# A change to a kernel

A Trainium2 kernel in Tile. Each change is traced through the code before it is run; then its result is given, and at the end why.

## The inputs

From the reference program:

~~~python
D_MODEL = 2048
BATCH = 1
SEQ = 256
DEPTH = 1
CHUNK = 64
GLA_HEADS = 4
GLA_V = D_MODEL // 2
GLA_DV = GLA_V // GLA_HEADS
GLA_DK = GLA_DV // 2
GLA_QK = GLA_HEADS * GLA_DK
GLA_LOWRANK = 16
GLA_TAU = 16.0
CONV_WIDTH = D_MODEL // 2
CONV_K = 3
D_FF = 11 * D_MODEL // 4
EPS = 1e-6
SPLITS = (GLA_QK, GLA_QK, GLA_V, GLA_V, GLA_LOWRANK,
          CONV_WIDTH, CONV_WIDTH, CONV_WIDTH, D_MODEL, D_MODEL)
N_IN = sum(SPLITS)
kernel_name = "hybrid_gla_shortconv_convffn_adaln"
_drawn_inputs = setup_inputs
def setup_inputs(seed: int = 0) -> dict:
    key = jax.random.key(seed)
    ks = jax.random.split(key, 16)
    nrm = lambda k, shape, scale: jax.random.normal(k, shape, jnp.float32) * scale
    return {
        "x": nrm(ks[0], (BATCH, SEQ, D_MODEL), 1.0),
        "c": nrm(ks[1], (BATCH, D_MODEL), 1.0),
        "w_ada": nrm(ks[2], (DEPTH, D_MODEL, 6 * D_MODEL), 0.5 * D_MODEL ** -0.5),
        "b_ada": nrm(ks[3], (DEPTH, 6 * D_MODEL), 0.01),
        "norm_g": 1.0 + nrm(ks[4], (DEPTH, 4, D_MODEL), 0.05),
        "w_in": nrm(ks[5], (DEPTH, D_MODEL, N_IN), D_MODEL ** -0.5),
        "w_a2": nrm(ks[6], (DEPTH, GLA_LOWRANK, GLA_QK), GLA_LOWRANK ** -0.5),
        "b_a2": nrm(ks[7], (DEPTH, GLA_QK), 0.1),
        "gla_norm_g": 1.0 + nrm(ks[8], (DEPTH, GLA_DV), 0.05),
        "w_out_gla": nrm(ks[9], (DEPTH, GLA_V, D_MODEL), GLA_V ** -0.5),
        "conv_mix_w": nrm(ks[10], (DEPTH, CONV_K, CONV_WIDTH), 0.5),
        "w_out_conv": nrm(ks[11], (DEPTH, CONV_WIDTH, D_MODEL), CONV_WIDTH ** -0.5),
        "w_o": nrm(ks[12], (DEPTH, D_MODEL, D_MODEL), D_MODEL ** -0.5),
        "w_up": nrm(ks[13], (DEPTH, D_MODEL, 2 * D_FF), D_MODEL ** -0.5),
        "ffn_conv_w": nrm(ks[14], (DEPTH, CONV_K, D_FF), 0.5),
        "w_down": nrm(ks[15], (DEPTH, D_FF, D_MODEL), D_FF ** -0.5),
    }
def setup_inputs(seed=0):
    import zlib
    import numpy as np
    out = dict(_drawn_inputs(seed))
    spreads = {}
    factors = {'b_ada': 3.39, 'b_a2': 7.13, 'gla_norm_g': 7.474}
    for name, (base, spread) in spreads.items():
        noise = np.random.default_rng([zlib.crc32(name.encode()), seed]).standard_normal(out[name].shape)
        drawn = base * np.exp(spread * noise) if base else spread * noise
        out[name] = __import__('jax').numpy.asarray(drawn.astype(out[name].dtype))
    for name, factor in factors.items():
        out[name] = (out[name] * factor).astype(out[name].dtype)
    return out
~~~

## The kernel

This version passes the check below.

~~~python
from contextlib import ExitStack
import concourse.bass as bass
import concourse.tile as tile
from concourse import mybir
from concourse.masks import make_identity, make_lower_triangular
from concourse._compat import with_exitstack
F32 = mybir.dt.float32
F32R = mybir.dt.float32r
AF = mybir.ActivationFunctionType
ALU = mybir.AluOpType
AX = mybir.AxisListType
PSUM = bass.MemoryType.PSUM
P = 128
T = 256
D = 2048
KD = D // P
H = 4
DK = 128
DV = 256
LR = 16
CW = 1024
FF = 5632
NFF = FF // P
EPS = 1e-6
TAU = 16.0
KT = 2
NC = 512
C_Q, C_K, C_V, C_R, C_LR = 0, 512, 1024, 2048, 3072
C_CB, C_CC, C_CX = 3088, 4112, 5136
C_GA, C_GB = 6160, 8208
RAW_BUFS, SPLIT_BUFS = 6, 3
LOOK_SPLIT, LOOK_DMA = 3, 7
T1 = 4
LAG = 4
HOLD = 3
KEEP = 1
SLICES = [(0, 4), (4, 8), (8, 12), (12, 16)]
BURST, SPARE, AFTER, DELAY = 0, 3, 1, 2
ON_PE = {(0, k) for k in (9, 11, 13)}
@with_exitstack
def hybrid_layer(ctx, tc, x, c, w_ada, b_ada, norm_g, w_in, w_a2, b_a2, gla_norm_g,
                 w_out_gla, conv_mix_w, w_out_conv, w_o, w_up, ffn_conv_w, w_down, out):
    nc = tc.nc
    pool = ctx.enter_context(tc.tile_pool(name="sb", bufs=1))
    psum = ctx.enter_context(tc.tile_pool(name="ps", bufs=1, space=PSUM))
    count = [0]
    def sb(shape, tag, bufs=1, dt=F32):
        count[0] += 1
        return pool.tile(list(shape), dt, tag=tag, bufs=bufs, name=f"{tag}_{count[0]}")
    def mm_banks():
        count[0] += 1
        return psum.tile([P, 2, 512], F32, tag="mm", bufs=3, name=f"mm_{count[0]}")
    def sm_bank():
        count[0] += 1
        return psum.tile([P, 512], F32, tag="sm", bufs=2, name=f"sm_{count[0]}")
    def t2(cols=512):
        return sb([P, cols], "t2", 4)
    def t1(cols=T):
        return sb([P, cols], "t1", T1)
    def f(ap):
        return ap.bitcast(F32)
    ident = sb([P, P], "ident")
    make_identity(nc, ident)
    ones = sb([P, P], "ones")
    nc.vector.memset(ones, 1.0)
    eps = sb([P, 1], "eps")
    nc.vector.memset(eps, EPS)
    tri = sb([P, P], "tri")
    make_lower_triangular(nc, tri, 1.0, diag=False)
    nc.gpsimd.memset(tri[64:128, 0:64], 0.0)
    sel = sb([P, 32], "sel")
    nc.vector.reduce_sum(sel, ident.rearrange("p (q m) -> p m q", q=4), axis=AX.X)
    sel2 = sb([P, 2, 32], "sel2")
    nc.gpsimd.memset(sel2, 0.0)
    for i in range(2):
        nc.vector.tensor_copy(sel2[64 * i:64 * i + 64, i, :], sel[64 * i:64 * i + 64, :])
    x_tok = sb([P, 2, D], "XF")
    v_c = t2(P)
    nc.sync.dma_start(v_c[0:16, :], c.rearrange("b (r p) -> (b r) p", p=P))
    for s in range(2):
        nc.sync.dma_start(x_tok[:, s, :], x[0, s * P:(s + 1) * P, :])
    v_1 = t2(P)
    nc.scalar.dma_start(v_1[0:96, :], b_ada.rearrange("l (r p) -> (l r) p", p=P))
    v_2 = t2(P)
    nc.scalar.dma_start(v_2[0:64, :], norm_g.rearrange("l n (r p) -> (l n r) p", p=P))
    nc.scalar.dma_start(v_2[64:88, :], conv_mix_w.rearrange("l k (r p) -> (l k r) p", p=P))
    nc.scalar.dma_start(v_2[88:90, :], gla_norm_g.rearrange("l (r p) -> (l r) p", p=P))
    def to_cols(src, rows, tag):
        ps = sm_bank()
        nc.tensor.transpose(ps[:, 0:rows], src, ident[0:rows, 0:rows])
        t = sb([P, rows], tag)
        nc.vector.tensor_copy(t, ps[:, 0:rows])
        return t
    c_col = to_cols(v_c[0:16, :], 16, "ccol")
    sil = sb([P, KD], "sil")
    nc.scalar.activation(sil, c_col, AF.Sigmoid)
    nc.vector.tensor_mul(sil, sil, c_col)
    b_col = to_cols(v_1[0:96, :], 96, "bcol")
    p_col = to_cols(v_2[0:90, :], 90, "pcol")
    ng = lambda i: p_col[:, 16 * i:16 * (i + 1)]
    cw = lambda k, j: p_col[:, 64 + 8 * k + j:64 + 8 * k + j + 1]
    gln = lambda i: p_col[:, 88 + i:89 + i]
    f_col = sb([P, 132], "fcol")
    w_lr_raw = sb([P, KD, LR], "lrraw")
    w_a2b = sb([2 * LR + 1, 512], "wa2")
    fw = lambda k, j: f_col[:, NFF * k + j:NFF * k + j + 1]
    def rstd(src, n):
        r = sb([P, 2], "rs2", 2)
        nc.scalar.activation(r, src, AF.Sqrt, scale=1.0 / n, bias=eps)
        nc.vector.reciprocal(r, r)
        ps = sm_bank()
        for s in range(2):
            dg = t1(P)
            nc.vector.tensor_scalar_mul(dg, ident, r[:, s:s + 1])
            nc.tensor.matmul(ps[:, s * P:(s + 1) * P], ones, dg, start=True, stop=True)
        return ps[:, 0:T]
    def warm(func):
        nc.scalar.activation(sb([P, 1], "warm", 2), eps, func)
    def over(row, n):
        return row.rearrange("p (o t) -> p o t", o=1).to_broadcast([P, n, T])
    ssq = sb([P, 2], "ssq")
    for s in range(2):
        junk = sb([P, D], "g8", 5)
        nc.scalar.activation(junk, x_tok[:, s, :], AF.Square, accum_out=ssq[:, s:s + 1])
    r0 = sb([P, 2], "r0")
    xn = sb([P, KD, T], "B")
    for s in range(2):
        r = r0[:, s:s + 1]
        nc.scalar.activation(r, ssq[:, s:s + 1], AF.Sqrt, scale=1.0 / D, bias=eps)
        nc.vector.reciprocal(r, r)
        xt = sb([P, D], "g8", 5)
        nc.vector.tensor_scalar_mul(xt, x_tok[:, s, :], r)
        for q in range(4):
            ps = sm_bank()
            for a in range(4):
                nc.tensor.transpose(ps[:, a * P:(a + 1) * P], xt[:, (4 * q + a) * P:(4 * q + a + 1) * P], ident)
            nc.scalar.copy(xn[:, 4 * q:4 * q + 4, s * P:(s + 1) * P], ps.rearrange("p (a t) -> p a t", a=4))
    h_hi = sb([P, KD, T + 2], "H1", 1, F32R)
    h_lo = sb([P, KD, T], "H2", 1, F32R)
    mod1 = sb([P, 2, KD], "mod1")
    bmod1 = sb([P, 2, KD], "bmod1")
    nc.vector.tensor_copy(bmod1[:, 0, :], b_col[:, 0:16])
    nc.vector.tensor_scalar_add(bmod1[:, 1, :], b_col[:, 16:32], 1.0)
    acc_s, cols_s = {}, {}
    folded = []
    def fold(acc):
        n = acc.shape[-1]
        tr = sb([P, CW], "raw", RAW_BUFS)[:, 0:n]
        nc.vector.transpose(tr, acc)
        part = sb([P, 32], "fold", 4)[:, 0:n // 32]
        folded.append(nc.vector.reduce_sum(part, tr.rearrange("p (b j) -> p b j", j=32), axis=AX.X).ins)
        return part.rearrange("p (c r) -> p r c", r=4)
    def fold_cols(ps, part, first, last):
        for r in range(4):
            nc.tensor.matmul(ps[32 * r:32 * r + 32, 0:part.shape[-1]], sel, part[:, r, :],
                             start=first, stop=last, skip_group_check=True)
    def sum_cols(s, lhs, rhs):
        a, b = SLICES[s]
        n = b - a
        first = s not in cols_s
        if first:
            cols_s[s] = sm_bank()
        for j in range(2):
            for q in range(n):
                nc.tensor.matmul(cols_s[s][:, n * j + q:n * j + q + 1], lhs[:, j, q * P:(q + 1) * P], rhs,
                                 start=first and j == 0 and q == 0, stop=False, skip_group_check=True)
    def make_h(s):
        with tc.high_priority():
            make_h_(s)
    def make_h_(s):
        a, b = SLICES[s]
        n = b - a
        first = s not in cols_s
        ps = sm_bank() if first else cols_s.pop(s)
        fold_cols(ps, acc_s.pop(s), first, True)
        m = mod1[:, :, a:b]
        nc.vector.tensor_add(m, ps[:, 0:2 * n].rearrange("p (j q) -> p j q", j=2), bmod1[:, :, a:b])
        nc.vector.tensor_mul(m[:, 1, :], m[:, 1, :], ng(0)[:, a:b])
        for k in range(a, b):
            scale, bias = mod1[:, 1, k:k + 1], mod1[:, 0, k:k + 1]
            h = t1()
            if s == 0:
                nc.scalar.activation(h_hi[:, k, 0:T], xn[:, k, :], AF.Identity, scale=scale, bias=bias)
                nc.vector.tensor_scalar(h, xn[:, k, :], scale, bias, op0=ALU.mult, op1=ALU.add)
            else:
                nc.scalar.activation(h, xn[:, k, :], AF.Identity, scale=scale, bias=bias)
                nc.scalar.copy(h_hi[:, k, 0:T], h)
            sub = nc.vector.tensor_sub(h_lo[:, k, :], h, f(h_hi[:, k, 0:T]))
            if k == 1:
                folded.append(sub.ins)
    class Chunk:
        def __init__(self, group, k0):
            self.g, self.k0 = group, k0
        def dma(self):
            g = self.g
            self.raw = sb([P, KT, NC], "raw", RAW_BUFS)
            r = g.row0 + self.k0 * P
            nc.sync.dma_start(
                self.raw, g.w[r:r + KT * P, g.n0:g.n0 + NC].rearrange("(t p) n -> p t n", p=P))
        def split(self):
            self.hi = sb([P, KT, NC], "whi", SPLIT_BUFS, F32R)
            nc.scalar.copy(self.hi, self.raw)
            self.lo = sb([P, KT, NC], "wlo", SPLIT_BUFS, F32R)
            nc.vector.tensor_sub(self.lo, self.raw, f(self.hi))
        def mm(self):
            self.g.mm(self)
    class Feat:
        def __init__(self, w, n0, kts, hi, lo, post, row0=0, pair=True, cols=T, segs=None, per=4, apart=False):
            self.w, self.n0, self.kts, self.hi, self.lo = w, n0, kts, hi, lo
            self.post, self.row0, self.pair, self.cols = post, row0, pair, cols
            self.segs, self.per, self.apart = segs or [(0, kts)], per, apart
        def chunks(self):
            return [Chunk(self, k) for k in range(0, self.kts, KT)]
        def mm(self, ch):
            seg = [i for i, (a, b) in enumerate(self.segs) if a <= ch.k0 < b][0]
            first, last = ch.k0 == self.segs[seg][0], ch.k0 + KT == self.segs[seg][1]
            if first:
                self.ps = [mm_banks() for _ in range(1 if self.pair and not self.apart else 2)]
            for j in range(4):
                if self.apart:
                    dst = self.ps[j // 2][:, 0, (j % 2) * T:(j % 2 + 1) * T]
                elif self.pair:
                    dst = self.ps[0][:, j // 2, (j % 2) * T:(j % 2 + 1) * T]
                else:
                    dst = self.ps[j // 2][:, j % 2, 0:self.cols]
                first_in_bank = first and (j % 2 == 0 or not self.pair)
                for t in range(KT):
                    k = ch.k0 + t
                    n = slice(j * P, (j + 1) * P)
                    end = last and t == KT - 1
                    for i, (w, m, cols) in enumerate((
                        (ch.hi, self.hi, self.cols), (ch.hi, self.lo, T), (ch.lo, self.hi, self.cols))):
                        nc.tensor.matmul(
                            dst[:, 0:cols], w[:, t, n], m(k, cols),
                            start=first_in_bank and t == 0 and i == 0, stop=end and i == 2,
                            skip_group_check=True)
                if last and (not self.pair or self.apart) and j % 2:
                    ps = self.ps[j // 2]
                    self.post(j - 1, tiles(ps[:, 0, :]) if self.apart else ps)
            if last and self.pair and not self.apart:
                v = self.ps[0].rearrange("p b (a t) -> p (b a) t", a=2)
                for j in range(0, 4, self.per):
                    if len(self.segs) > 1:
                        self.post(j, v[:, j:j + self.per, :], seg)
                    else:
                        self.post(j, v[:, j:j + self.per, :])
    class Tok:
        def __init__(self, w, n0, kts, hi, lo, post, row0=0, segs=None, tail=False):
            self.w, self.n0, self.kts, self.hi, self.lo = w, n0, kts, hi, lo
            self.post, self.row0, self.tail = post, row0, tail
            self.segs = segs or [(0, kts)]
            self.held = []
        def chunks(self):
            return [Chunk(self, k) for k in range(0, self.kts, KT)]
        def mm(self, ch):
            seg = [i for i, (a, b) in enumerate(self.segs) if a <= ch.k0 < b][0]
            first, last = ch.k0 == self.segs[seg][0], ch.k0 + KT == self.segs[seg][1]
            if first:
                self.ps = mm_banks()
                self.out = [mm_banks()[:, 0, :] if self.tail and s else self.ps[:, s, :] for s in range(2)]
            self.held.append((ch, first, last))
            if self.tail and self.kts - HOLD * KT <= ch.k0 and not last:
                return
            for s in range(2):
                for c, first, last in self.held:
                    for t in range(KT):
                        k = c.k0 + t
                        for i, (m, w) in enumerate(((self.hi, c.hi), (self.hi, c.lo), (self.lo, c.hi))):
                            nc.tensor.matmul(
                                self.out[s], m(k, T)[:, s * P:(s + 1) * P], w[:, t, :],
                                start=first and t == 0 and i == 0,
                                stop=last and t == KT - 1 and i == 2)
                if last and self.tail:
                    self.post(s, self.out[s])
            self.held = []
            if last and not self.tail:
                if len(self.segs) > 1:
                    self.post(self.ps, seg)
                else:
                    self.post(self.ps)
    class Gemv:
        def __init__(self, mod, half, k, done):
            self.c0, self.k, self.done = mod * D + half * CW, k, done
            self.state = None
        def dma(self):
            self.raw = sb([P, CW], "raw", RAW_BUFS)
            nc.sync.dma_start(self.raw, w_ada[0, self.k * P:(self.k + 1) * P, self.c0:self.c0 + CW])
        def split(self):
            if self.k == 0:
                gemv_acc[self.c0] = sb([P, CW], "acc", 1)
                nc.vector.tensor_scalar_mul(gemv_acc[self.c0], self.raw, sil[:, 0:1])
            else:
                a = gemv_acc[self.c0]
                nc.vector.scalar_tensor_tensor(
                    a, self.raw, sil[:, self.k:self.k + 1], a, op0=ALU.mult, op1=ALU.add)
            if self.k == KD - 1:
                self.done(gemv_acc.pop(self.c0))
        def mm(self):
            pass
    class Ada:
        def __init__(self, s, k):
            self.s, self.k = s, k
            a, b = SLICES[s]
            self.c0, self.n = a * P, (b - a) * P
        def dma(self):
            self.raw = sb([P, 2, self.n], "raw", RAW_BUFS)
            for j in range(2):
                nc.sync.dma_start(self.raw[:, j, :], w_ada[0, self.k * P:(self.k + 1) * P,
                                                           j * D + self.c0:j * D + self.c0 + self.n])
        def split(self):
            s, k = self.s, self.k
            if (s, k) not in ON_PE:
                sc = sil[:, k:k + 1]
                if s not in acc_s:
                    acc_s[s] = sb([P, 2, self.n], "c4", 2)
                    nc.vector.tensor_scalar_mul(acc_s[s], self.raw, sc)
                else:
                    a = acc_s[s]
                    nc.vector.scalar_tensor_tensor(a, self.raw, sc, a, op0=ALU.mult, op1=ALU.add)
            if k == KD - 1:
                with tc.high_priority():
                    acc_s[s] = fold(acc_s[s].rearrange("p j n -> p (j n)"))
        def mm(self):
            s = self.s
            if (s, self.k) in ON_PE:
                sum_cols(s, self.raw, sil[:, self.k:self.k + 1])
            if self.k == KD - 1:
                hooks.setdefault(pos[2] + (DELAY if s else 0), []).append(lambda: make_h(s))
    def run_all(g):
        for _ in g:
            pass
    gemv_acc = {}
    stream = []
    hooks = {}
    pos = [0, 0, 0]
    def pump(n_mm, look_dma=LOOK_DMA, each=None):
        for _ in range(n_mm):
            i = pos[2]
            ch = stream[i]
            while pos[0] < min(len(stream), i + 1 + look_dma) and pos[0] < pos[1] + RAW_BUFS:
                stream[pos[0]].dma()
                pos[0] += 1
            while pos[1] < min(len(stream), i + 1 + LOOK_SPLIT, KD + 1 if i < KD else len(stream)):
                if pos[1] >= pos[0]:
                    stream[pos[0]].dma()
                    pos[0] += 1
                if KD <= pos[1] < KD + AFTER:
                    with tc.issue_after(folded[min(pos[1] - KD, 1)]):
                        stream[pos[1]].split()
                else:
                    stream[pos[1]].split()
                pos[1] += 1
            stream[i].mm()
            for g in hooks.pop(i, ()):
                g()
            pos[2] += 1
            if each and isinstance(ch, Chunk):
                each()
    hh = lambda k, n: h_hi[:, k, 0:n]
    hl = lambda k, n: h_lo[:, k, 0:n]
    win = w_in[0]
    cc_t = {}
    yb = {}
    def post_cc(g):
        def post(j, v):
            cc_t[g] = sb([P, 2, 4, T], "g8", 5)
            nc.scalar.copy(cc_t[g][:, 0], v)
        return post
    def conv(dst, pt, w):
        for a in range(2):
            nc.scalar.mul(dst[:, a, :], pt[:, a, 0:T], w(0, a))
            for i in (1, 2):
                nc.vector.scalar_tensor_tensor(dst[:, a, :], pt[:, a, i:T + i], w(i, a), dst[:, a, :],
                                               op0=ALU.mult, op1=ALU.add)
    def padded():
        pt = sb([P, 2, T + 2], "pt", 2)
        nc.gpsimd.memset(pt[:, :, 0:2], 0.0)
        return pt
    def post_cx(g):
        def post(j, v):
            pt = padded()
            nc.vector.tensor_mul(pt[:, :, 2:], v, cc_t[g][:, 0, j:j + 2, :])
            conv(cc_t[g][:, 1, j:j + 2, :], pt, lambda i, a: cw(i, 4 * g + j + a))
        return post
    def split_pair(hi, lo, src):
        copy = nc.scalar.copy(hi, src)
        nc.vector.tensor_sub(lo, src, f(hi))
        return copy.ins
    def tiles(t, n=2):
        return t.rearrange("p (a t) -> p a t", a=n)
    def post_cb(g):
        def post(j, v):
            if not yb:
                yb["t"] = sb([P, 2, 8, T], "B", 1, F32R)
            t = tiles(t2())
            nc.vector.tensor_mul(t, v, cc_t[g][:, 1, j:j + 2, :])
            k = 4 * g + j
            split_pair(yb["t"][:, 0, k:k + 2, :], yb["t"][:, 1, k:k + 2, :], t)
        return post
    gb_t, ga_t = {}, {}
    def gather(d, ps, seg, scale=None):
        if seg == 0:
            if scale is None:
                nc.scalar.copy(d, ps)
            else:
                nc.scalar.mul(d, ps, scale)
        elif scale is None:
            nc.vector.tensor_add(d, ps, d)
        else:
            nc.vector.scalar_tensor_tensor(d, ps, scale, d, op0=ALU.mult, op1=ALU.add)
    def post_gb(g):
        def post(j, v, seg=0):
            if not gb_t:
                gb_t["t"] = sb([P, KD, T], "A")
            gather(gb_t["t"][:, 4 * g + j:4 * g + j + 4, :], v, seg)
        return post
    def post_yb(g):
        def post(j, v):
            u = gb_t["t"][:, 4 * g + j:4 * g + j + 4, :]
            nc.vector.tensor_mul(u, v, u)
        return post
    qk, vt, sr, og = {}, {}, {}, {}
    def post_q(j, v, seg):
        if not qk:
            qk["t"] = sb([P, 2, 1024], "g8", 5)
        gather(tiles(qk["t"][:, 0], 4), v, seg, DK ** -0.5)
    def post_k(ps, seg):
        gather(qk["t"][:, 1].rearrange("p (s n) -> p s n", s=2), ps, seg)
    def post_v(g):
        def post(ps, seg):
            if not vt:
                vt["t"] = sb([P, 2, CW], "g8", 5)
            gather(vt["t"][:, :, g * 512:(g + 1) * 512], ps, seg)
        return post
    def post_r(g):
        def post(j, v, seg):
            if not sr:
                sr["t"] = sb([P, 8, T], "g8", 5)
            gather(sr["t"][:, 4 * g + j:4 * g + j + 4, :], v, seg)
        return post
    def gates():
        for g in range(4):
            d = gb_t["t"][:, 4 * g:4 * g + 4, :]
            nc.scalar.activation(d, d, AF.Sigmoid)
            yield
        for j in range(4):
            d = sr["t"][:, 2 * j:2 * j + 2, :]
            t = t2()
            tv = t.rearrange("p (a t) -> p a t", a=2)
            nc.scalar.activation(tv, d, AF.Sigmoid)
            nc.vector.tensor_mul(d, d, tv)
            yield
    def post_ga(g):
        def post(j, v):
            if not ga_t:
                ga_t["t"] = sb([P, KD, T], "B")
            nc.scalar.copy(ga_t["t"][:, 4 * g + j:4 * g + j + 4, :], v)
        return post
    dtot = sb([P, 16], "dtot")
    def gla_gates():
        yield from gates()
        w2 = sb([P, KD, 2 * LR], "t2", 4, F32R)
        nc.scalar.copy(w2[:, :, 0:LR], w_lr_raw)
        nc.vector.tensor_sub(w2[:, :, LR:], w_lr_raw, f(w2[:, :, 0:LR]))
        yield
        ps = sm_bank()
        for k in range(KD):
            nc.tensor.matmul(ps[0:2 * LR, 0:T], w2[:, k, :], hh(k, T), start=k == 0, stop=False, skip_group_check=True)
            nc.tensor.matmul(ps[0:LR, 0:T], w2[:, k, 0:LR], hl(k, T), start=False, stop=k == KD - 1,
                             skip_group_check=True)
            if k % 4 == 3:
                yield
        lrT = sb([2 * LR + 1, T], "t1", T1)
        nc.vector.memset(lrT[2 * LR:, :], 1.0)
        nc.vector.tensor_copy(lrT[0:2 * LR, :], ps[0:2 * LR, 0:T])
        yield
        ls = sb([P, 2, 512], "c4", 2)
        for s in range(2):
            z = sm_bank()
            nc.tensor.matmul(z, lrT[:, s * P:(s + 1) * P], w_a2b, start=True, stop=True)
            a = t2()
            nc.scalar.activation(a, z, AF.Abs)
            nc.scalar.activation(a, a, AF.Exp, scale=-1.0)
            nc.scalar.activation(a, a, AF.Ln, bias=1.0)
            nc.vector.scalar_tensor_tensor(ls[:, s, :], z, 0.0, a, op0=ALU.min, op1=ALU.subtract)
            yield
        yield
        kd = qk["t"][:, 1].rearrange("p (s d) -> p s d", s=2)
        for s in range(2):
            sx = sm_bank()
            nc.tensor.matmul(sx, tri, ls[:, s, :], start=True, stop=True)
            dec = t2()
            nc.scalar.activation(dec, sx, AF.Exp, scale=1.0 / TAU)
            nc.vector.tensor_mul(kd[:, s, :], kd[:, s, :], dec)
            yield
        parts_ = [fold(ls[:, s, :]) for s in range(2)]
        yield
        yield
        yield
        ps = sm_bank()
        for s in range(2):
            for i in range(2):
                c4 = 2 * s + i
                for r in range(4):
                    nc.tensor.matmul(ps[32 * r:32 * r + 32, 4 * c4:4 * c4 + 4], sel2[:, i, :], parts_[s][:, r, :],
                                     start=True, stop=True, skip_group_check=True)
        nc.scalar.activation(dtot, ps[:, 0:16], AF.Exp, scale=1.0 / TAU)
    def gla_heads():
        kd = qk["t"][:, 1].rearrange("p (s d) -> p s d", s=2)
        og["hi"] = sb([P, 8, T], "g8", 5, F32R)
        og["lo"] = sb([P, 8, T], "g8", 5, F32R)
        v = vt["t"]
        for h in range(H):
            S = sb([P, 4, DV], "c4", 2)
            kv = [sm_bank(), sm_bank()]
            for c4 in range(4):
                s, half = c4 // 2, c4 % 2
                rows = slice(64 * half, 64 * half + 64)
                nc.tensor.matmul(kv[half][:, s * DV:(s + 1) * DV], kd[rows, s, h * DK:(h + 1) * DK],
                                 v[rows, s, h * DV:(h + 1) * DV], start=True, stop=True)
            yield
            nc.scalar.copy(S[:, 0, :], kv[0][:, 0:DV])
            for c4 in range(1, 4):
                nc.vector.scalar_tensor_tensor(
                    S[:, c4, :], S[:, c4 - 1, :], dtot[:, 4 * c4 + h:4 * c4 + h + 1],
                    kv[c4 % 2][:, (c4 // 2) * DV:(c4 // 2 + 1) * DV], op0=ALU.mult, op1=ALU.add)
            yield
            yield
            po = sm_bank()
            qT = qk["t"][:, 0].rearrange("p (h t) -> p h t", h=4)[:, h, :]
            for dv in range(2):
                for c4 in range(4):
                    nc.tensor.matmul(po[:, dv * T + c4 * 64:dv * T + (c4 + 1) * 64],
                                     S[:, c4, dv * P:(dv + 1) * P], qT[:, c4 * 64:(c4 + 1) * 64],
                                     start=True, stop=True)
            sq = t2()
            nc.scalar.activation(sq, po, AF.Square)
            yield
            sum2 = t1()
            nc.vector.tensor_add(sum2, sq[:, 0:T], sq[:, T:2 * T])
            yield
            pm = sm_bank()
            nc.tensor.matmul(pm[:, 0:T], ones, sum2, start=True, stop=True)
            yield
            rs = t1()
            nc.scalar.activation(rs, pm[:, 0:T], AF.Sqrt, scale=1.0 / DV, bias=eps)
            nc.vector.reciprocal(rs, rs)
            yield
            o = t2()
            ov = o.rearrange("p (a t) -> p a t", a=2)
            nc.vector.tensor_mul(ov, po.rearrange("p (a t) -> p a t", a=2), over(rs, 2))
            for dv in range(2):
                nc.vector.scalar_tensor_tensor(ov[:, dv, :], ov[:, dv, :], gln(dv), sr["t"][:, 2 * h + dv, :],
                                               op0=ALU.mult, op1=ALU.mult)
            og["last"] = split_pair(og["hi"][:, 2 * h:2 * h + 2, :], og["lo"][:, 2 * h:2 * h + 2, :], ov)
            yield
    m_t, y_t = {}, {}
    gg1 = sb([P, KD], "gg1")
    def post_ya(g):
        def post(j, v):
            if not m_t:
                m_t["hi"] = sb([P, KD, T + 2], "H1", 1, F32R)
                m_t["lo"] = sb([P, KD, T], "H2", 1, F32R)
            k = 4 * g + j
            t = tiles(t2())
            nc.vector.tensor_mul(t, v, ga_t["t"][:, k:k + 2, :])
            nc.vector.tensor_add(t, t, gb_t["t"][:, k:k + 2, :])
            split_pair(m_t["hi"][:, k:k + 2, 0:T], m_t["lo"][:, k:k + 2, :], t)
        return post
    ys = sb([P, 2, 4], "ys")
    r1 = sb([P, 2], "r1")
    rows = {}
    def to_rows(name, cols, tag, bufs, after):
        ps = sm_bank()
        nc.tensor.transpose(ps[0:KD, 0:P], cols, ident)
        by = t1(P)
        nc.vector.tensor_copy(by[0:KD, :], ps[0:KD, 0:P])
        yield
        rows[name] = sb([P, D], tag, bufs)
        for q in range(4):
            ps = sm_bank()
            for j in range(4):
                nc.tensor.matmul(ps[:, j * P:(j + 1) * P], ident[0:KD, 4 * q + j:4 * q + j + 1].to_broadcast([KD, P]),
                                 by[0:KD, :], start=True, stop=True)
            with tc.issue_after(after):
                nc.scalar.copy(rows[name][:, 512 * q:512 * (q + 1)], ps)
            yield
    def post_y(i):
        n = slice(512 * i, 512 * (i + 1))
        def squares(s, ps):
            nc.scalar.activation(t2(), ps, AF.Square, accum_out=ys[:, s, i:i + 1])
        def post(ps):
            if not y_t:
                y_t["t"] = sb([P, 2, D], "A")
            for s in range(2):
                squares(s, ps[:, s, :])
            g = rows["g1"][:, n].rearrange("p (o n) -> p o n", o=1).to_broadcast([P, 2, 512])
            nc.vector.tensor_mul(y_t["t"][:, :, n], ps, g)
        def post_last(s, ps):
            with tc.high_priority():
                squares(s, ps)
                nc.vector.tensor_mul(y_t["t"][:, s, n], ps, rows["g1"][:, n])
                r = r1[:, s:s + 1]
                nc.vector.reduce_sum(r, ys[:, s, :], axis=AX.X)
                nc.scalar.activation(r, r, AF.Sqrt, scale=1.0 / D, bias=eps)
                nc.vector.reciprocal(r, r)
        return post_last if i == 3 else post
    s2 = sb([P, KD], "s2")
    sh2 = sb([P, KD], "sh2")
    def cols_of(dst, add, mul, mod, half):
        def done(acc):
            part = fold(acc)
            hooks.setdefault(pos[1] + LAG, []).append(lambda: cols(part))
        def cols(part):
            ps = sm_bank()
            fold_cols(ps, part, True, True)
            ks = slice(8 * half, 8 * half + 8)
            b = b_col[:, 16 * mod + 8 * half:16 * mod + 8 * half + 8]
            if add:
                nc.vector.scalar_tensor_tensor(dst[:, ks], ps[:, 0:8], add, b, op0=ALU.add, op1=ALU.add)
            else:
                nc.vector.tensor_add(dst[:, ks], ps[:, 0:8], b)
            if mul is not None:
                nc.vector.tensor_mul(dst[:, ks], dst[:, ks], mul[:, ks])
        return done
    gg2 = sb([P, KD], "gg2")
    gemvs = []
    for mod, dst, add, mul in ((2, gg1, None, ng(1)), (4, s2, 1.0, ng(2)), (3, sh2, None, None)):
        for half in range(2):
            d = cols_of(dst, add, mul, mod, half)
            gemvs += [Gemv(mod, half, k, d) for k in range(KD)]
    gemvs2 = []
    for half in range(2):
        d = cols_of(gg2, None, ng(3), 5, half)
        gemvs2 += [Gemv(5, half, k, d) for k in range(KD)]
    def merge(chunks, extra, every):
        got, n = [], 0.0
        for ch in chunks:
            got.append(ch)
            n += 1.0 / every
            while n >= 1.0 and extra:
                got.append(extra.pop(0))
                n -= 1.0
        return got
    early = [Feat(win, C_GB + 512 * i, KD, hh, hl, post_gb(i), segs=SLICES if i >= KEEP else None) for i in range(4)]
    early += [Feat(win, C_Q, KD, hh, hl, post_q, segs=SLICES), Tok(win, C_K, KD, hh, hl, post_k, segs=SLICES)]
    early += [Tok(win, C_V + 512 * i, KD, hh, hl, post_v(i), segs=SLICES) for i in range(2)]
    early += [Feat(win, C_R + 512 * i, KD, hh, hl, post_r(i), segs=SLICES) for i in range(2)]
    ech = [g.chunks() for g in early]
    stream += [Ada(0, k) for k in range(KD)]
    for s, (a, b) in enumerate(SLICES):
        part = [ch for g in ech for ch in g if a <= ch.k0 < b]
        nxt = [Ada(s + 1, k) for k in range(KD)] if s + 1 < len(SLICES) else []
        stream += part[:2] + nxt[:BURST]
        nxt = nxt[BURST:]
        stream += merge(part[2:], nxt, (len(part) - 2 - SPARE) / (KD - BURST))
        assert not nxt
    n_early = len(stream)
    late = []
    for g in (Feat(win, C_CC, KD, hh, hl, post_cc(0)), Feat(win, C_CX, KD, hh, hl, post_cx(0), per=2),
              Feat(win, C_CB, KD, hh, hl, post_cb(0), per=2),
              Feat(win, C_CC + 512, KD, hh, hl, post_cc(1)), Feat(win, C_CX + 512, KD, hh, hl, post_cx(1), per=2),
              Feat(win, C_CB + 512, KD, hh, hl, post_cb(1), per=2)):
        late += g.chunks()
    pre_to = late[-1]
    ybh = lambda k, n: yb["t"][:, 0, k, 0:n]
    ybl = lambda k, n: yb["t"][:, 1, k, 0:n]
    for i in range(4):
        late += Feat(w_out_conv[0], 512 * i, 8, ybh, ybl, post_yb(i)).chunks()
    gla_at = late[-1]
    for i in range(4):
        late += Feat(win, C_GA + 512 * i, KD, hh, hl, post_ga(i)).chunks()
    gla_to = late[-1]
    ogh = lambda k, n: og["hi"][:, k, 0:n]
    ogl = lambda k, n: og["lo"][:, k, 0:n]
    for i in range(4):
        late += Feat(w_out_gla[0], 512 * i, 8, ogh, ogl, post_ya(i), per=2).chunks()
    mh = lambda k, n: m_t["hi"][:, k, 0:n]
    ml = lambda k, n: m_t["lo"][:, k, 0:n]
    for i in range(4):
        late += Tok(w_o[0], 512 * i, KD, mh, ml, post_y(i), tail=i == 3).chunks()
    late = merge(late, gemvs, (len(late) - 8) / len(gemvs))
    assert not gemvs
    stream += late
    n_mixer = len(stream)
    xs = {}
    xh = lambda k, n: xs["hi"][:, k, 0:n]
    xl = lambda k, n: xs["lo"][:, k, 0:n]
    r2 = {}
    act = {}
    gl = {}
    def normed(ps):
        b = sb([P, 2], "bias", 4)
        nc.vector.reduce_sum(b, ps[:, :, T:T + 2], axis=AX.X)
        t = tiles(t2())
        nc.vector.tensor_mul(t, ps[:, :, 0:T], over(r2["t"], 2))
        return t, b
    def post_gate(g):
        def post(j, ps):
            if j == 0:
                gl[g] = sb([P, 4, T], "c4", 2)
            t, b = normed(ps)
            pt = padded()
            for a in range(2):
                nc.scalar.activation(pt[:, a, 2:], t[:, a, :], AF.Identity, bias=b[:, a:a + 1])
            cv = tiles(t2())
            conv(cv, pt, lambda i, a: fw(i, 4 * g + j + a))
            nc.scalar.activation(gl[g][:, j:j + 2, :], cv, AF.Gelu_apprx_tanh)
        return post
    def post_up(g):
        def post(j, ps):
            if j == 0:
                act[g] = sb([P, 2, 4, T], "g8", 5, F32R)
            t, b = normed(ps)
            for a in range(2):
                nc.vector.scalar_tensor_tensor(t[:, a, :], t[:, a, :], b[:, a:a + 1], gl[g][:, j + a, :],
                                               op0=ALU.add, op1=ALU.mult)
            split_pair(act[g][:, 0, j:j + 2, :], act[g][:, 1, j:j + 2, :], t)
        return post
    yp = {}
    zs = sb([P, 8], "zs")
    def post_down(part, i):
        n = slice(512 * i, 512 * (i + 1))
        def sums(s):
            d = yp["t"][:, s, n]
            j = t2()
            nc.scalar.activation(j, d, AF.Square, accum_out=zs[:, 4 * s + i:4 * s + i + 1])
            nc.vector.tensor_mul(d, d, rows["g2"][:, n])
        def post(ps):
            if not yp:
                yp["t"] = sb([P, 2, D], "A")
            d = yp["t"][:, :, n]
            if part == 0:
                nc.scalar.copy(d, ps)
            else:
                nc.vector.tensor_add(d, ps, d)
            if part == 2:
                for s in range(2):
                    sums(s)
        def post_last(s, ps):
            d = yp["t"][:, s, n]
            nc.vector.tensor_add(d, ps, d)
            sums(s)
            finish(s)
        return post_last if part == 2 and i == 3 else post
    z = sb([P, 2], "zr")
    def finish(s):
        nc.vector.reduce_sum(z[:, s:s + 1], zs[:, 4 * s:4 * s + 4], axis=AX.X)
        nc.scalar.activation(z[:, s:s + 1], z[:, s:s + 1], AF.Sqrt, scale=1.0 / D, bias=eps)
        nc.vector.reciprocal(z[:, s:s + 1], z[:, s:s + 1])
        o = sb([P, D], "g8", 5)
        for i in range(4):
            n = slice(512 * i, 512 * (i + 1))
            nc.vector.scalar_tensor_tensor(o[:, n], yp["t"][:, s, n], z[:, s:s + 1], x_tok[:, s, n],
                                           op0=ALU.mult, op1=ALU.add)
            (nc.sync if i % 2 else nc.scalar).dma_start(out[0, s * P:(s + 1) * P, n], o[:, n])
    ffn = []
    parts = ((0, 4), (4, 8), (8, 11))
    for part, (a, b) in enumerate(parts):
        for g in range(a, b):
            ffn += Feat(w_up[0], 512 * g, KD, xh, xl, post_gate(g), pair=False, cols=T + 2).chunks()
            ffn += Feat(w_up[0], FF + 512 * g, KD, xh, xl, post_up(g), pair=False, cols=T + 2).chunks()
        ah = lambda k, n, a=a: act[a + k // 4][:, 0, k % 4, 0:n]
        al = lambda k, n, a=a: act[a + k // 4][:, 1, k % 4, 0:n]
        for i in range(4):
            ffn += Tok(w_down[0], 512 * i, 4 * (b - a), ah, al, post_down(part, i), row0=a * 512,
                       tail=part == 2 and i == 3).chunks()
    g2_at = gemvs2[-1]
    stream += ffn[:16] + merge(ffn[16:], gemvs2, 6)
    assert not gemvs2
    bg = None
    def later_loads():
        v_3 = t2(2 * P)
        nc.sync.dma_start(
            v_3[0:66, :].rearrange("r (a p) -> r a p", p=P),
            ffn_conv_w.rearrange("l k (r p) -> (l k r) p", p=P).rearrange("(a r) p -> r a p", r=66),
        )
        nc.sync.dma_start(w_lr_raw, w_in[0, :, C_LR:C_LR + LR].rearrange("(t p) n -> p t n", p=P))
        for i in range(2):
            nc.sync.dma_start(w_a2b[i * LR:(i + 1) * LR, :], w_a2[0])
        nc.sync.dma_start(w_a2b[2 * LR:, :], b_a2)
        for a in range(2):
            ps = sm_bank()
            nc.tensor.transpose(ps[:, 0:66], v_3[0:66, a * P:(a + 1) * P], ident[0:66, 0:66])
            nc.vector.tensor_copy(f_col[:, 66 * a:66 * (a + 1)], ps[:, 0:66])
    def step_bg():
        if bg is not None:
            next(bg, None)
    pump(n_early - 16)
    later_loads()
    pump(16)
    bg = gla_gates()
    pump(stream.index(pre_to) + 1 - pos[2], each=step_bg)
    run_all(bg)
    bg = None
    pump(stream.index(gla_at) + 1 - pos[2])
    bg = gla_heads()
    pump(stream.index(gla_to) + 1 - pos[2], each=step_bg)
    run_all(bg)
    nc.scalar.activation(ga_t["t"], ga_t["t"], AF.Sigmoid)
    bg = None
    bg = to_rows("g1", gg1, "g8", 5, og["last"])
    pump(6, each=step_bg)
    run_all(bg)
    bg = None
    pump(n_mixer - 4 - pos[2])
    warm(AF.Sqrt)
    pump(4)
    ssq2 = sb([P, 2, 4], "ssq2")
    with tc.high_priority():
        xs["hi"] = sb([P, KD, T + 2], "H1", 1, F32R)
        xs["lo"] = sb([P, KD, T], "H2", 1, F32R)
        nc.vector.tensor_copy(xs["hi"][:, :, T], sh2)
        nc.vector.tensor_sub(xs["hi"][:, :, T + 1], sh2, f(xs["hi"][:, :, T]))
        for q in range(4):
            n = slice(512 * q, 512 * (q + 1))
            for s in range(2):
                nc.vector.scalar_tensor_tensor(x_tok[:, s, n], y_t["t"][:, s, n], r1[:, s:s + 1], x_tok[:, s, n],
                                               op0=ALU.mult, op1=ALU.add)
            for k in range(4 * q, 4 * q + 4, 2):
                ps = sm_bank()
                for a in range(2):
                    for s in range(2):
                        nc.tensor.transpose(ps[:, a * T + s * P:a * T + (s + 1) * P],
                                            x_tok[:, s, (k + a) * P:(k + a + 1) * P], ident)
                for a in range(2):
                    sc, x1 = s2[:, k + a:k + a + 1], ps[:, a * T:(a + 1) * T]
                    hi = xs["hi"][:, k + a, 0:T]
                    nc.scalar.mul(hi, x1, sc)
                    nc.vector.scalar_tensor_tensor(xs["lo"][:, k + a, :], x1, sc, f(hi),
                                                   op0=ALU.mult, op1=ALU.subtract)
    def norm2():
        for q in range(4):
            for s in range(2):
                nc.scalar.activation(t2(), x_tok[:, s, 512 * q:512 * (q + 1)], AF.Square,
                                     accum_out=ssq2[:, s, q:q + 1])
            yield
        ssqr = sb([P, 2], "ssqr")
        nc.vector.reduce_sum(ssqr, ssq2, axis=AX.X)
        yield
        with tc.high_priority():
            r2["t"] = sb([P, T], "rms", 1)
            nc.scalar.copy(r2["t"], rstd(ssqr, D))
    bg = norm2()
    pump(1)
    pump(6, each=step_bg)
    run_all(bg)
    bg = None
    pump(stream.index(g2_at) + 4 - pos[2])
    bg = to_rows("g2", gg2, "B", 1, og["last"])
    pump(6, each=step_bg)
    run_all(bg)
    bg = None
    pump(len(stream) - pos[2])
_INS = ["x", "c", "w_ada", "b_ada", "norm_g", "w_in", "w_a2", "b_a2", "gla_norm_g", "w_out_gla",
        "conv_mix_w", "w_out_conv", "w_o", "w_up", "ffn_conv_w", "w_down"]
def kernel(**inputs):
    import numpy as _np
    import concourse.bacc as _bacc
    from concourse.bass_utils import run_bass_kernel_spmd as _run
    nc = _bacc.Bacc("TRN2", target_bir_lowering=False, num_devices=1)
    arrays, args = {}, []
    for name in _INS:
        a = _np.ascontiguousarray(inputs[name])
        arrays[f"in_{name}_dram"] = a
        args.append(nc.dram_tensor(f"in_{name}_dram", a.shape, mybir.dt.from_np(a.dtype), kind="ExternalInput").ap())
    args.append(nc.dram_tensor("out_dram", (1, T, D), F32, kind="ExternalOutput").ap())
    with tile.TileContext(nc) as tc:
        hybrid_layer(tc, *args)
    r = _run(nc, [arrays], core_ids=[0])
    return r.results[0]["out_dram"]
~~~

## The check

Each version is built for the chip and then run in the instruction-level simulator with its race detector on. The run must end, and the outputs must be finite and agree with the reference within bounds. A version can fail by a data race, a semaphore race, a deadlock, NaN or inf, wrong values, a read of memory that it has not written, or a refusal by the build. The simulator fills memory that was never written with NaN and refuses most reads of bytes that still belong to an earlier tile. Tile gives a tile its slot at its first write; tiles of one tag take their slots in the order in which the code first writes them, while other ready work may be reordered; a deadlock over slots is found when the kernel is built.

## Change 1, to the kernel above

~~~diff
--- before.py
+++ after.py
@@ -28,9 +28,10 @@
 C_Q, C_K, C_V, C_R, C_LR = 0, 512, 1024, 2048, 3072
 C_CB, C_CC, C_CX = 3088, 4112, 5136
 C_GA, C_GB = 6160, 8208
-RAW_BUFS, SPLIT_BUFS = 6, 3
-LOOK_SPLIT, LOOK_DMA = 3, 7
+RAW_BUFS, SPLIT_BUFS = 5, 4
+LOOK_SPLIT, LOOK_DMA = 4, 8
 T1 = 4
+LEAD = 4
 LAG = 4
 HOLD = 3
 KEEP = 1
@@ -101,8 +102,6 @@
     cw = lambda k, j: p_col[:, 64 + 8 * k + j:64 + 8 * k + j + 1]
     gln = lambda i: p_col[:, 88 + i:89 + i]
     f_col = sb([P, 132], "fcol")
-    w_lr_raw = sb([P, KD, LR], "lrraw")
-    w_a2b = sb([2 * LR + 1, 512], "wa2")
     fw = lambda k, j: f_col[:, NFF * k + j:NFF * k + j + 1]
     def rstd(src, n):
         r = sb([P, 2], "rs2", 2)
@@ -362,9 +361,10 @@
     cc_t = {}
     yb = {}
     def post_cc(g):
-        def post(j, v):
-            cc_t[g] = sb([P, 2, 4, T], "g8", 5)
-            nc.scalar.copy(cc_t[g][:, 0], v)
+        def post(j, v, seg):
+            if seg == 0:
+                cc_t[g] = sb([P, 2, 4, T], "g8", 5)
+            gather(cc_t[g][:, 0], v, seg)
         return post
     def conv(dst, pt, w):
         for a in range(2):
@@ -433,32 +433,41 @@
             gather(vt["t"][:, :, g * 512:(g + 1) * 512], ps, seg)
         return post
     def post_r(g):
-        def post(j, v, seg):
+        def post(j, v):
             if not sr:
                 sr["t"] = sb([P, 8, T], "g8", 5)
-            gather(sr["t"][:, 4 * g + j:4 * g + j + 4, :], v, seg)
-        return post
-    def gates():
+            nc.scalar.copy(sr["t"][:, 4 * g + j:4 * g + j + 4, :], v)
+        return post
+    def sigmoids(t, done=lambda g: True):
         for g in range(4):
-            d = gb_t["t"][:, 4 * g:4 * g + 4, :]
+            while not done(g):
+                yield
+            d = t[:, 4 * g:4 * g + 4, :]
             nc.scalar.activation(d, d, AF.Sigmoid)
             yield
+    def silus(t):
         for j in range(4):
-            d = sr["t"][:, 2 * j:2 * j + 2, :]
-            t = t2()
-            tv = t.rearrange("p (a t) -> p a t", a=2)
-            nc.scalar.activation(tv, d, AF.Sigmoid)
-            nc.vector.tensor_mul(d, d, tv)
+            d = t[:, 2 * j:2 * j + 2, :]
+            g = tiles(t2())
+            nc.scalar.activation(g, d, AF.Sigmoid)
+            nc.vector.tensor_mul(d, d, g)
             yield
     def post_ga(g):
         def post(j, v):
             if not ga_t:
                 ga_t["t"] = sb([P, KD, T], "B")
             nc.scalar.copy(ga_t["t"][:, 4 * g + j:4 * g + j + 4, :], v)
+            ga_t["done"] = g + 1
         return post
     dtot = sb([P, 16], "dtot")
     def gla_gates():
-        yield from gates()
+        w_lr_raw = sb([P, KD, LR], "t1", T1)
+        w_a2b = sb([2 * LR + 1, 512], "t2", 4)
+        nc.sync.dma_start(w_lr_raw, w_in[0, :, C_LR:C_LR + LR].rearrange("(t p) n -> p t n", p=P))
+        for i in range(2):
+            nc.sync.dma_start(w_a2b[i * LR:(i + 1) * LR, :], w_a2[0])
+        nc.sync.dma_start(w_a2b[2 * LR:, :], b_a2)
+        yield from sigmoids(gb_t["t"])
         w2 = sb([P, KD, 2 * LR], "t2", 4, F32R)
         nc.scalar.copy(w2[:, :, 0:LR], w_lr_raw)
         nc.vector.tensor_sub(w2[:, :, LR:], w_lr_raw, f(w2[:, :, 0:LR]))
@@ -475,15 +484,20 @@
         nc.vector.tensor_copy(lrT[0:2 * LR, :], ps[0:2 * LR, 0:T])
         yield
         ls = sb([P, 2, 512], "c4", 2)
+        z, e = [], []
         for s in range(2):
-            z = sm_bank()
-            nc.tensor.matmul(z, lrT[:, s * P:(s + 1) * P], w_a2b, start=True, stop=True)
-            a = t2()
-            nc.scalar.activation(a, z, AF.Abs)
-            nc.scalar.activation(a, a, AF.Exp, scale=-1.0)
-            nc.scalar.activation(a, a, AF.Ln, bias=1.0)
-            nc.vector.scalar_tensor_tensor(ls[:, s, :], z, 0.0, a, op0=ALU.min, op1=ALU.subtract)
-            yield
+            z.append(sm_bank())
+            nc.tensor.matmul(z[s], lrT[:, s * P:(s + 1) * P], w_a2b, start=True, stop=True)
+            yield
+        for s in range(2):
+            e.append(t2())
+            nc.scalar.activation(e[s], z[s], AF.Abs)
+            nc.scalar.activation(e[s], e[s], AF.Exp, scale=-1.0)
+        yield
+        for s in range(2):
+            nc.scalar.activation(e[s], e[s], AF.Ln, bias=1.0)
+            nc.vector.scalar_tensor_tensor(ls[:, s, :], z[s], 0.0, e[s], op0=ALU.min, op1=ALU.subtract)
+        yield
         yield
         kd = qk["t"][:, 1].rearrange("p (s d) -> p s d", s=2)
         for s in range(2):
@@ -506,6 +520,7 @@
                                      start=True, stop=True, skip_group_check=True)
         nc.scalar.activation(dtot, ps[:, 0:16], AF.Exp, scale=1.0 / TAU)
     def gla_heads():
+        yield from silus(sr["t"])
         kd = qk["t"][:, 1].rearrange("p (s d) -> p s d", s=2)
         og["hi"] = sb([P, 8, T], "g8", 5, F32R)
         og["lo"] = sb([P, 8, T], "g8", 5, F32R)
@@ -645,29 +660,29 @@
     early = [Feat(win, C_GB + 512 * i, KD, hh, hl, post_gb(i), segs=SLICES if i >= KEEP else None) for i in range(4)]
     early += [Feat(win, C_Q, KD, hh, hl, post_q, segs=SLICES), Tok(win, C_K, KD, hh, hl, post_k, segs=SLICES)]
     early += [Tok(win, C_V + 512 * i, KD, hh, hl, post_v(i), segs=SLICES) for i in range(2)]
-    early += [Feat(win, C_R + 512 * i, KD, hh, hl, post_r(i), segs=SLICES) for i in range(2)]
+    early += [Feat(win, C_CC + 512 * i, KD, hh, hl, post_cc(i), segs=SLICES) for i in range(2)]
     ech = [g.chunks() for g in early]
     stream += [Ada(0, k) for k in range(KD)]
     for s, (a, b) in enumerate(SLICES):
         part = [ch for g in ech for ch in g if a <= ch.k0 < b]
-        nxt = [Ada(s + 1, k) for k in range(KD)] if s + 1 < len(SLICES) else []
+        if s + 1 == len(SLICES):
+            last_slice = part
+            break
+        nxt = [Ada(s + 1, k) for k in range(KD)]
         stream += part[:2] + nxt[:BURST]
         nxt = nxt[BURST:]
         stream += merge(part[2:], nxt, (len(part) - 2 - SPARE) / (KD - BURST))
         assert not nxt
-    n_early = len(stream)
     late = []
-    for g in (Feat(win, C_CC, KD, hh, hl, post_cc(0)), Feat(win, C_CX, KD, hh, hl, post_cx(0), per=2),
-              Feat(win, C_CB, KD, hh, hl, post_cb(0), per=2),
-              Feat(win, C_CC + 512, KD, hh, hl, post_cc(1)), Feat(win, C_CX + 512, KD, hh, hl, post_cx(1), per=2),
-              Feat(win, C_CB + 512, KD, hh, hl, post_cb(1), per=2)):
+    for g in (Feat(win, C_CX, KD, hh, hl, post_cx(0), per=2), Feat(win, C_CB, KD, hh, hl, post_cb(0), per=2),
+              Feat(win, C_CX + 512, KD, hh, hl, post_cx(1), per=2), Feat(win, C_CB + 512, KD, hh, hl, post_cb(1), per=2),
+              Feat(win, C_R, KD, hh, hl, post_r(0)), Feat(win, C_R + 512, KD, hh, hl, post_r(1))):
         late += g.chunks()
-    pre_to = late[-1]
+    gla_at = late[-1]
     ybh = lambda k, n: yb["t"][:, 0, k, 0:n]
     ybl = lambda k, n: yb["t"][:, 1, k, 0:n]
     for i in range(4):
         late += Feat(w_out_conv[0], 512 * i, 8, ybh, ybl, post_yb(i)).chunks()
-    gla_at = late[-1]
     for i in range(4):
         late += Feat(win, C_GA + 512 * i, KD, hh, hl, post_ga(i)).chunks()
     gla_to = late[-1]
@@ -679,7 +694,9 @@
     ml = lambda k, n: m_t["lo"][:, k, 0:n]
     for i in range(4):
         late += Tok(w_o[0], 512 * i, KD, mh, ml, post_y(i), tail=i == 3).chunks()
-    late = merge(late, gemvs, (len(late) - 8) / len(gemvs))
+    early_to = last_slice[-1]
+    late = last_slice + late
+    late = late[:LEAD] + merge(late[LEAD:], gemvs, (len(late) - LEAD - 8) / len(gemvs))
     assert not gemvs
     stream += late
     n_mixer = len(stream)
@@ -775,10 +792,6 @@
             v_3[0:66, :].rearrange("r (a p) -> r a p", p=P),
             ffn_conv_w.rearrange("l k (r p) -> (l k r) p", p=P).rearrange("(a r) p -> r a p", r=66),
         )
-        nc.sync.dma_start(w_lr_raw, w_in[0, :, C_LR:C_LR + LR].rearrange("(t p) n -> p t n", p=P))
-        for i in range(2):
-            nc.sync.dma_start(w_a2b[i * LR:(i + 1) * LR, :], w_a2[0])
-        nc.sync.dma_start(w_a2b[2 * LR:, :], b_a2)
         for a in range(2):
             ps = sm_bank()
             nc.tensor.transpose(ps[:, 0:66], v_3[0:66, a * P:(a + 1) * P], ident[0:66, 0:66])
@@ -786,19 +799,18 @@
     def step_bg():
         if bg is not None:
             next(bg, None)
-    pump(n_early - 16)
+    pump(stream.index(early_to) + 1 - 16)
     later_loads()
     pump(16)
     bg = gla_gates()
-    pump(stream.index(pre_to) + 1 - pos[2], each=step_bg)
+    pump(stream.index(gla_at) + 1 - pos[2], each=step_bg)
     run_all(bg)
-    bg = None
-    pump(stream.index(gla_at) + 1 - pos[2])
-    bg = gla_heads()
+    def gla_then_gates():
+        yield from gla_heads()
+        yield from sigmoids(ga_t["t"], lambda g: ga_t["done"] > g)
+    bg = gla_then_gates()
     pump(stream.index(gla_to) + 1 - pos[2], each=step_bg)
     run_all(bg)
-    nc.scalar.activation(ga_t["t"], ga_t["t"], AF.Sigmoid)
-    bg = None
     bg = to_rows("g1", gg1, "g8", 5, og["last"])
     pump(6, each=step_bg)
     run_all(bg)
~~~

### Trace

1. The diff in order.
 - Constants: raw goes from 6 slots to 5, whi and wlo from 3 to 4. `LOOK_SPLIT` becomes 4, `LOOK_DMA` 8, and `LEAD` is new.
 - Tags lrraw and wa2 disappear. `w_lr_raw` moves to t1 and `w_a2b` to t2, both loaded inside `gla_gates`.
 - `post_cc` becomes segmented and `post_r` unsegmented.
 - `gates` splits into `sigmoids` and `silus`; `post_ga` records `done`.
 - The `z` tiles (PSUM tag sm, 2 banks) now live together, beside `e` (t2).
 - `silus` opens `gla_heads`.
 - The CC groups move to `early`, the R groups to `late`; the last slice joins `late`, and the gemvs begin after 4 chunks.
 - The pump boundaries move, and the `ga_t` sigmoid becomes a background step.

2. Space, in bytes per partition. Large tags: XF 16384, t2 8192, t1 4096, g8 40960, B 16384, H1 16512, H2 16384, raw 5×4096=20480, acc 4096, c4 8192, whi and wlo 32768, pt 4160, A 16384, rms 1024. Together these are 206016. Small tags (ident, ones, tri, bcol, pcol, fcol, fold and the rest, each padded to 32) add about 4992, giving 211008. The Trainium skill's SBUF page gives 224 KiB less 16 KiB of scratch, about 212992. It fits with about 1.9 KiB left; growth over the old version is 1024. PSUM stays 3×2+2=8 banks.

3. Can five raw slots jam at the first fold? At i=11, pos[1]=15 and pos[0] runs to 20, so raws 15 to 19 are loading while 11 and 13 await `sum_cols`. Those two matmuls need only their own raw, `sil` and `cols_s[0]`, so they free their slots. `fold` then writes `tr` after raw 19: 16 to 19 hold four slots, and 15 is last read by the `scalar_tensor_tensor` just before. `tr` takes the fifth. Chunk 16's split is tied by `issue_after` to folded[0], which needs only `tr`. For later folds `pos[0] < pos[1] + RAW_BUFS` gives the same bound. No cycle forms.

4. Split slots: where no matmul is held back, at i the splits reach i+4, so up to five chunks against 4 slots. The fifth waits for `mm(i)`, which does not need it. The margin is that of 3 against a look-ahead of 3.

5. Is slice 3 of `h_hi` written before the last slice reads it? Each part has 20 chunks, and every=(20-2-3)/16=0.9375, so Ada(3,15) precedes the final 3 chunks. Its hook at +2 runs before `last_slice[0]`. Closed in program order, which Tile's dependencies follow.

6. g8, five slots: after junk and xt the order is qk, vt, cc0, cc1, sr, og hi, og lo, g1. At sr, five are live at most. The last CB post reads cc1 before the R chunks post, so og hi and og lo take the cc slots. g1 follows the heads, when qk, vt and sr are finished. `gather(cc_t[g][:, 0], v, seg)` gets [P,4,T] both sides; seg 0 copies and later ones add with one PSUM input. `post_r` receives `(j, v)` because its segs has length 1.

7. `w_lr_raw` [P,16,16] is 1024 bytes, exactly a t1 slot; `w_a2b` [33,512] is 2048, a t2 slot. Its rows 0-15, 16-31 and 32 are all loaded before the z matmul reads them. The t2 tiles live with it are w2 alone: the first `post_cb` comes at chunk c35, after `z[1]` at c31. Later, e[0], e[1] and a post tile make three of four. The t1 slot is released at w2.

8. Background steps: step n follows late chunk c(19+n), counted from the 20 chunks of the last slice. Step 5 writes w2, 6-9 run its matmuls, 10 writes lrT, 11 and 12 write z[0] and z[1], 13 does Abs/Exp, 14 Ln and the subtraction. Does a hook needing sm fall while both z are live? There are 164 late chunks and 96 gemvs; every=(164-4-8)/96=1.583. Gemv 16 follows c29, at late index 45, so its hook runs at 49. Indices 46, 48 and 49 are c30, c31 and c32. The hook therefore lands between steps 12 and 13, with both sm banks held: a third tile is wanted.

9. Following that to an end: `cols(part)` waits for a z release. That needs Abs, Exp, Ln and `scalar_tensor_tensor(ls...)`, which depend on z, t2 and c4, none on `cols` or on any later sm tile. Between hook and step 14 the ACT work also includes splits at index 54 (c35) and 55 (a gemv). c35's whi slot comes from c31, whose matmul precedes the hook. Nothing circles back, since other ready work may be reordered past the waiting `cols` work, so it costs a stall only.

10. The heads hold kv pairs and po with pm. A hook tile between them waits on kv or pm readers, which need no later sm tile; between po and pm it is transient and leaves a bank. po needs pm, but a hook in front of pm frees itself by its DVE read.

11. `sigmoids(ga_t["t"], ...)` is evaluated after 4+4×8=36 yields. Step 37 follows GA chunk 21, so `ga_t` exists with done=2. g2 is posted at step 40 and g3 at 48, each inside `mm` before `each()`. `run_all` finishes before `post_ya` reads `ga_t`. `gb_t` is sigmoided at steps 1-4, after all its segments at c19 and before `post_yb`. `sr` is complete at `gla_at`, before `silus`.

12. Tag B: xn ends with make_h(3), yb is read by w_out_conv before `post_ga` first writes. gg1 needs 32 gemvs, reached near c55; `to_rows` starts after c115. The last gemv leaves 8 chunks, so its hook at +4 is popped before sh2 is read.

13. Weighing: the riskiest new access is the `cols` tile at late index 49 while z[0] and z[1] hold both sm banks; it closes because `nc.vector.scalar_tensor_tensor(ls[:, s, :], z[s], 0.0, e[s], ...)` frees them without it. The narrow space margin is next. Values are the same sums regrouped. The forecast is a pass, with a slot deadlock as the main remaining risk.

Verdict before the run: it passes the check (chance of passing: 83 in 100).

### Result

The version passed the check.

## Why change 1 passed

A near version read memory that it had not written, or went out of bounds:

~~~text
RuntimeError: Attempt to read data for sbuf tensor B_785_5409 (id: 706) accessed memory that's potentially conflicting with
  - B_512_3391 (line 49, id: 458)
~~~

From that version to this one (the hunks that bear on the fault; 6 others are left out):

~~~diff
--- before.py
+++ after.py
@@ -440,6 +439,8 @@
             nc.scalar.copy(sr["t"][:, 4 * g + j:4 * g + j + 4, :], v)
         return post
-    def sigmoids(t):
+    def sigmoids(t, done=lambda g: True):
         for g in range(4):
+            while not done(g):
+                yield
             d = t[:, 4 * g:4 * g + 4, :]
             nc.scalar.activation(d, d, AF.Sigmoid)
@@ -457,7 +458,14 @@
                 ga_t["t"] = sb([P, KD, T], "B")
             nc.scalar.copy(ga_t["t"][:, 4 * g + j:4 * g + j + 4, :], v)
+            ga_t["done"] = g + 1
         return post
     dtot = sb([P, 16], "dtot")
     def gla_gates():
+        w_lr_raw = sb([P, KD, LR], "t1", T1)
+        w_a2b = sb([2 * LR + 1, 512], "t2", 4)
+        nc.sync.dma_start(w_lr_raw, w_in[0, :, C_LR:C_LR + LR].rearrange("(t p) n -> p t n", p=P))
+        for i in range(2):
+            nc.sync.dma_start(w_a2b[i * LR:(i + 1) * LR, :], w_a2[0])
+        nc.sync.dma_start(w_a2b[2 * LR:, :], b_a2)
         yield from sigmoids(gb_t["t"])
         w2 = sb([P, KD, 2 * LR], "t2", 4, F32R)
@@ -800,5 +808,5 @@
     def gla_then_gates():
         yield from gla_heads()
-        yield from sigmoids(ga_t["t"])
+        yield from sigmoids(ga_t["t"], lambda g: ga_t["done"] > g)
     bg = gla_then_gates()
     pump(stream.index(gla_to) + 1 - pos[2], each=step_bg)
~~~

The place most easily broken is the sigmoid over `ga_t["t"]`, now a background step that runs while the GA chunks are still being multiplied.

`gla_heads` yields 4 times in `silus` and 8 times for each of 4 heads, 36 in all. The pump covers 16 `w_out_conv` chunks, then 32 GA chunks; group g posts at chunk 24, 32, 40 or 48. Steps 37 and 38 take groups 0 and 1. At step 39 `done` is 2, so `while not done(g): yield` holds group 2 until step 40. There `post_ga` has set `ga_t["done"] = g + 1` inside `mm`, before `each()`. Group 3 waits until 48.

The near version calls `sigmoids(ga_t["t"])` with no test, so step 39 reads group 2 and step 40 group 3, each before its own copy, which comes at 40 and 48. Tag B has one slot, so those bytes still belong to the previous tile. The message names two B tiles, B_785 read against B_512: likely `ga_t` and `yb`.

The deciding rule comes from the message and the stated check: most reads of bytes that still belong to an earlier tile are refused, this activation's among them. Tile orders a read after writes already traced; it cannot order it after a write the code issues later. The unchanged kernel was protected by one activation issued after `run_all(bg)`.

On a chip. No chip run of this version is shown, and a pass in the simulator leaves that open.

The trace in hindsight. The forecast was right. Step 11 decided it: it counts 36 yields, finds `done` equal to 2 at step 37, and places the group 2 and 3 posts at 40 and 48, "each inside `mm` before `each()`". It elides the lambda and does not quote the `while not done(g)` loop, and step 13 names the `cols` bank as the riskiest access instead.

Two of its details are false, and neither changes the verdict. Step 5 says that Ada(3,15) precedes the final 3 chunks: in floating point `1.0 / every` falls just below 16/15, so `merge` pops it only after the 16th chunk of `part[2:]` and 2 chunks follow. The hook at +2 still runs before `last_slice[0]`, but with no chunk to spare. Step 9 counts the gemv's split at index 55 as ACT work, while `Gemv.split` issues on `nc.vector` alone. Recounted: 211008 bytes, every=1.583, Gemv 16 at late index 45, its hook at 49 and gg1's 32nd gemv after c54 all agree with the code.

The pass settles for build and simulator the narrow space margin, the five raw slots at the fold, and the `cols` tile that wants a third sm bank while both z tiles are held.

To carry over. When a whole-tile operation is cut into background steps that run beside the tile's producers, count the step at which each piece is read against the step at which it is written, and find the guard that holds back a reader that gets there first.
